# A change to a kernel

A Trainium2 kernel in Tile. Each change is traced through the code before it is run; then its result is given, and at the end why.

## The inputs

From the reference program:

~~~python
D_MODEL = 1024
BATCH = 1
SEQ = 256
DEPTH = 2
CHUNK = 64
Q_BLOCK = 128
EPS = 1e-6
ROPE_THETA = 10000.0
A_HEADS = D_MODEL // 128
A_DK = 64
A_DV = 64
B_HEADS = D_MODEL // 128
B_DH = 64
C_DH = 64
C_DV = 2 * C_DH
C_HEADS = D_MODEL // C_DV
N_GROUPS = 4
EXPERTS_PER_GROUP = 8
TOP_K_IN_GROUP = 2
D_EXPERT = D_MODEL // 2
N_EVEN = (DEPTH + 1) // 2
N_ODD = DEPTH // 2
_EVEN_COLS = (A_HEADS * A_DK, A_HEADS * A_DK, A_HEADS * A_DV, A_HEADS * A_DV,
              B_HEADS * B_DH, B_HEADS * B_DH, B_HEADS * B_DH, B_HEADS)
EVEN_IN = sum(_EVEN_COLS)
EVEN_SPLITS = tuple(int(c) for c in np.cumsum(_EVEN_COLS)[:-1])
EVEN_OUT = A_HEADS * A_DV + B_HEADS * B_DH
ODD_IN = C_HEADS * (2 * C_DH + 2 * C_DH + C_DV)
ODD_OUT = C_HEADS * C_DV
kernel_name = 'hybrid_hgrn2_fox_diffattn_hmoe'
~~~

The reference program's inputs, by name, type and shape:

~~~text
x: float32 [1, 256, 1024]
positions: int32 [1, 256]
hgrn_lb_logits: float32 [2, 512]
norm_mix: float32 [2, 1024]
norm_ffn: float32 [2, 1024]
even_w_in: float32 [1, 1024, 3592]
even_w_out: float32 [1, 1024, 1024]
fox_f_bias: float32 [1, 8]
hgrn_out_norm: float32 [1, 64]
fox_q_norm: float32 [1, 64]
fox_k_norm: float32 [1, 64]
odd_w_in: float32 [1, 1024, 3072]
odd_w_out: float32 [1, 1024, 1024]
diff_q_norm: float32 [1, 64]
diff_k_norm: float32 [1, 64]
diff_lambda_q1: float32 [1, 64]
diff_lambda_k1: float32 [1, 64]
diff_lambda_q2: float32 [1, 64]
diff_lambda_k2: float32 [1, 64]
diff_subln: float32 [1, 128]
moe_router_group: float32 [2, 1024, 4]
moe_router_expert: float32 [2, 4, 1024, 8]
moe_w_gate: float32 [2, 4, 8, 1024, 512]
moe_w_up: float32 [2, 4, 8, 1024, 512]
moe_w_down: float32 [2, 4, 8, 512, 1024]
~~~

## The kernel

This version passes the check below.

~~~python
import math
from contextlib import ExitStack
import concourse.bass as bass
import concourse.tile as tile
from concourse import mybir
from concourse._compat import with_exitstack
F32 = mybir.dt.float32
BF16 = mybir.dt.bfloat16
I32 = mybir.dt.int32
AF = mybir.ActivationFunctionType
ALU = mybir.AluOpType
AX = mybir.AxisListType
PSUM = bass.MemoryType.PSUM
P = 128
D = 1024
S = 256
NT = S // P
KD = D // P
FE = 512
NE = 32
CAP = 32
NEXTRA = 16
EPS = 1e-6
NEG = -1e30
LAMBDA_INIT = 0.8 - 0.6 * math.exp(-0.3)
C_ID, C_TRI, C_CM, C_LVL, C_SEL, C_IOTA = 0, 128, 256, 384, 576, 640
C_P4, C_P8, C_HP, C_KM, C_INV, C_EPS, C_ONE = 896, 900, 908, 910, 912, 944, 945
C_N = 946
def _pi2():
    out, rest = [], 2.0 * math.pi
    for bits in (6.28125,):
        out.append(bits)
        rest -= bits
    for q in (2.0 ** -17, 2.0 ** -27):
        c = math.floor(rest / q) * q
        out.append(c)
        rest -= c
    return out + [rest]
PI2 = _pi2()
V_GM, V_GF, V_LB, V_HG, V_SUB, V_LAM, V_FB = 0, 16, 32, 40, 41, 42, 46
V_FQ, V_FK, V_DQ, V_DK, V_N = 54, 118, 182, 246, 310
@with_exitstack
def hybrid_kernel(ctx: ExitStack, tc: tile.TileContext, x, pos, vec, wr, wbf, const,
                  w_in0, w_out0, w_in1, w_out1, w_gate, w_up, w_down, out, cap=CAP, nring=7):
    nc = tc.nc
    cst = ctx.enter_context(tc.tile_pool(name="cst", bufs=1))
    ring = ctx.enter_context(tc.tile_pool(name="ring", bufs=nring))
    sc = ctx.enter_context(tc.tile_pool(name="sc", bufs=2))
    ps = ctx.enter_context(tc.tile_pool(name="ps", bufs=2, space=PSUM))
    n_small = [0]
    def s4(shape, dt=F32):
        return sc.tile(shape, dt, name="s4", tag="s4", bufs=15)
    def s2(shape, dt=F32):
        return sc.tile(shape, dt, name="s2", tag="s2", bufs=6)
    def sm(shape, dt=F32):
        n_small[0] += 1
        return sc.tile(shape, dt, name=f"sm{n_small[0]}", tag="sm", bufs=16)
    def pa(shape):
        return ps.tile(shape, F32, name="pa", tag="pa", bufs=2)
    def pb(shape):
        return ps.tile(shape, F32, name="pb", tag="pb", bufs=2)
    def pc(shape):
        return ps.tile(shape, F32, name="pc", tag="pc", bufs=2)
    V, A, G, T = nc.vector, nc.scalar, nc.gpsimd, nc.tensor
    h = cst.tile([P, NT, D], F32, name="h")
    for t in range(NT):
        nc.sync.dma_start(out=h[:, t, :], in_=x[t * P:(t + 1) * P, :])
    ct = cst.tile([P, C_N], F32, name="ct")
    nc.scalar.dma_start(out=ct, in_=const)
    vt = cst.tile([P, V_N], F32, name="vt")
    nc.scalar.dma_start(out=vt, in_=vec)
    posi = cst.tile([P, NT], I32, name="posi")
    nc.scalar.dma_start(out=posi, in_=pos)
    wbt = cst.tile([P, KD, 8], F32, name="wbt")
    nc.scalar.dma_start(out=wbt, in_=wbf)
    wrt = cst.tile([P, 2, KD, 36], F32, name="wrt")
    nc.scalar.dma_start(out=wrt, in_=wr)
    ident = ct[:, C_ID:C_ID + P]
    tri = ct[:, C_TRI:C_TRI + P]
    cmask = ct[:, C_CM:C_CM + P]
    sel = ct[:, C_SEL:C_SEL + 64]
    eps = ct[:, C_EPS:C_EPS + 1]
    one = ct[:, C_ONE:C_ONE + 1]
    hpc = ct[:, C_HP:C_HP + 2]
    chunks = []
    def cols(w, n):
        v = w.rearrange("(p k) f -> p k f", k=KD)
        return [(v[:, :, 512 * j:512 * j + 512], KD) for j in n]
    def rows(w):
        v = w.rearrange("(k p) c -> p k c", p=P)
        return [(v[:, 4 * j:4 * j + 4, :], 4) for j in range(2)]
    gate_v = w_gate.rearrange("l g e (p k) f -> (l g e) p k f", k=KD)
    up_v = w_up.rearrange("l g e (p k) f -> (l g e) p k f", k=KD)
    down_v = w_down.rearrange("l g e (p k) f -> (l g e) p k f", k=4)
    def experts(l):
        r = []
        for e in range(NE):
            r += [(gate_v[l * NE + e], KD), (up_v[l * NE + e], KD), (down_v[l * NE + e], 4)]
        return r
    chunks += cols(w_in0, (1, 0, 3, 2, 4, 5, 6)) + rows(w_out0) + experts(0)
    chunks += cols(w_in1, (0, 2, 4, 1, 3, 5)) + rows(w_out1) + experts(1)
    issued = []
    taken = [0]
    def issue():
        if len(issued) < len(chunks):
            src, k = chunks[len(issued)]
            w = ring.tile([P, k, 4096 // k], F32, name="w", tag="w")
            nc.sync.dma_start(out=w, in_=src)
            issued.append(w)
    def take():
        w = issued[taken[0]]
        taken[0] += 1
        return w
    for _ in range(nring):
        issue()
    def rstd_of(dst, ssq, n):
        A.activation(out=dst, in_=ssq, func=AF.Ln, scale=1.0 / n, bias=eps)
        A.activation(out=dst, in_=dst, func=AF.Exp, scale=-0.5)
    def norm_perm():
        us = []
        for t in range(NT):
            junk = s4([P, D])
            ss = sm([P, 1])
            A.activation(out=junk, in_=h[:, t, :], func=AF.Square, accum_out=ss)
            rs = sm([P, 1])
            rstd_of(rs, ss, D)
            u = s4([P, KD, P])
            V.tensor_scalar(out=u, in0=h[:, t, :].rearrange("a (p k) -> a k p", k=KD), scalar1=rs, scalar2=None,
                            op0=ALU.mult)
            us.append(u)
        return us
    def to_uT(us, gain):
        uT = [s4([P, 4, S]) for _ in range(2)]
        for t in range(NT):
            for kh in range(2):
                pt = pb([P, 4, P])
                for k in range(4):
                    T.transpose(out=pt[:, k, :], in_=us[t][:, 4 * kh + k, :], identity=ident)
                V.tensor_tensor(out=uT[kh][:, :, t * P:(t + 1) * P], in0=pt,
                                in1=gain[:, 4 * kh:4 * kh + 4].unsqueeze(2).broadcast_to([P, 4, P]), op=ALU.mult)
        return lambda k, a=0, b=S: uT[k // 4][:, k % 4, a:b]
    def proj_tok(uT, w, t):
        pt = pa([P, 512])
        for k in range(KD):
            T.matmul(out=pt, lhsT=uT(k, t * P, (t + 1) * P), rhs=w[:, k, :], start=k == 0, stop=k == KD - 1)
        return pt
    def proj_T(uT, w, m2):
        pt = pa([P, 2, S])
        for m in range(2):
            c = (2 * m2 + m) * P
            for k in range(KD):
                T.matmul(out=pt[:, m, :], lhsT=w[:, k, c:c + P], rhs=uT(k), start=k == 0, stop=k == KD - 1)
        return pt
    def head_norm(pt):
        pv = pt.rearrange("p (n d) -> p n d", d=64)
        sq = s2([P, 8, 64])
        A.activation(out=sq, in_=pv, func=AF.Square)
        ss = sm([P, 8])
        V.tensor_reduce(out=ss, in_=sq, axis=AX.X, op=ALU.add)
        rs = sm([P, 8])
        rstd_of(rs, ss, 64)
        qn = s2([P, 8, 64])
        V.tensor_tensor(out=qn, in0=pv, in1=rs.unsqueeze(2).broadcast_to([P, 8, 64]), op=ALU.mult)
        return qn
    def transpose_heads(qn, dst, m0, t):
        pt = pb([P, 4, P])
        q2 = qn.rearrange("p n d -> p (n d)")
        for m in range(4):
            T.transpose(out=pt[:, m, :], in_=q2[:, m * P:(m + 1) * P], identity=ident)
        A.copy(out=dst[:, m0:m0 + 4, t * P:(t + 1) * P], in_=pt)
    def scores(qT, kT, m, bias0, bias1):
        pt = pc([P, 2, 512])
        for hp in range(2):
            r = slice(64 * hp, 64 * hp + 64)
            T.matmul(out=pt[:, hp, 0:P], lhsT=qT[r, m, 0:P], rhs=kT[r, m, 0:P], start=True, stop=True)
            T.matmul(out=pt[:, hp, P:P + S], lhsT=qT[r, m, P:S], rhs=kT[r, m, 0:S], start=True, stop=True)
        L = s4([P, 2, 384])
        mx = sm([P, 4])
        for hp in range(2):
            for t in range(NT):
                c = slice(0, P) if t == 0 else slice(P, P + S)
                i = 2 * hp + t
                V.tensor_tensor_reduce(out=L[:, hp, c], in0=pt[:, hp, c], in1=(bias0, bias1)[t](hp), scale=1.0,
                                       scalar=-3e38, op0=ALU.add, op1=ALU.max, accum_out=mx[:, i:i + 1])
        nm = sm([P, 4])
        V.tensor_scalar(out=nm, in0=mx, scalar1=-1.0, scalar2=None, op0=ALU.mult)
        sums = sm([P, 4])
        for hp in range(2):
            for t in range(NT):
                c = slice(0, P) if t == 0 else slice(P, P + S)
                i = 2 * hp + t
                A.activation(out=L[:, hp, c], in_=L[:, hp, c], func=AF.Exp, bias=nm[:, i:i + 1], scale=1.0,
                             accum_out=sums[:, i:i + 1])
        rc = sm([P, 4])
        V.reciprocal(out=rc, in_=sums)
        return L, rc
    def p_transposed(probs):
        pt = pc([P, 2, 512])
        for i, pr in enumerate(probs):
            for b in range(3):
                T.transpose(out=pt[:, i, b * P:(b + 1) * P], in_=pr[:, b * P:(b + 1) * P], identity=ident)
        PT = s4([P, 2, 384])
        A.copy(out=PT[:, 0, :], in_=pt[:, 0, 0:384])
        V.tensor_copy(out=PT[:, 1, :], in_=pt[:, 1, 0:384])
        return PT
    def apply_probs(ot, v0, v1, p0, p1):
        T.matmul(out=ot[:, 0:P], lhsT=v0, rhs=p0[:, 0:P], start=True, stop=True)
        T.matmul(out=ot[:, P:S], lhsT=v0, rhs=p0[:, P:S], start=True, stop=False)
        T.matmul(out=ot[:, P:S], lhsT=v1, rhs=p1, start=False, stop=True)
    def add_out(oT):
        acc = [pc([P, 2, 512]) for _ in range(NT)]
        for k in range(8):
            if k % 4 == 0:
                w = take()
            for t in range(NT):
                for n in range(2):
                    T.matmul(out=acc[t][:, n, :], lhsT=oT(k, t * P, (t + 1) * P),
                             rhs=w[:, k % 4, n * 512:(n + 1) * 512], start=k == 0, stop=k == 7)
            if k % 4 == 3:
                issue()
        for t in range(NT):
            V.tensor_tensor(out=h[:, t, :], in0=h[:, t, :], in1=acc[t].rearrange("p n c -> p (n c)"), op=ALU.add)
    def even():
        us = norm_perm()
        uT = to_uT(us, vt[:, V_GM:V_GM + 8])
        lb = sm([P, 4])
        oml = sm([P, 4])
        m_ = sm([P, 4])
        e2 = sm([P, 2, 4])
        lbl = vt[:, V_LB:V_LB + 8].rearrange("p (r m) -> p r m", r=2)
        V.tensor_tensor(out=m_, in0=lbl[:, 0, :], in1=lbl[:, 1, :], op=ALU.max)
        V.tensor_tensor(out=e2, in0=lbl, in1=m_.unsqueeze(1).broadcast_to([P, 2, 4]), op=ALU.subtract)
        A.activation(out=e2, in_=e2, func=AF.Exp)
        V.tensor_tensor(out=m_, in0=e2[:, 0, :], in1=e2[:, 1, :], op=ALU.add)
        V.reciprocal(out=m_, in_=m_)
        V.tensor_tensor(out=lb, in0=e2[:, 0, :], in1=m_, op=ALU.mult)
        V.tensor_scalar(out=oml, in0=lb, scalar1=-1.0, scalar2=1.0, op0=ALU.mult, op1=ALU.add)
        f = s4([P, 4, S])
        B = s4([P, 4, S])
        q = s4([P, 4, S])
        Aq = s4([P, 4, S])
        Ts = s4([P, 1024])
        flat = lambda a: a.rearrange("p m t -> p (m t)")
        w = take()
        for m2 in range(2):
            pt = proj_T(uT, w, m2)
            for m in range(2):
                mm = 2 * m2 + m
                A.activation(out=f[:, mm, :], in_=pt[:, m, :], func=AF.Sigmoid)
                V.tensor_scalar(out=f[:, mm, :], in0=f[:, mm, :], scalar1=oml[:, mm:mm + 1], scalar2=lb[:, mm:mm + 1],
                                op0=ALU.mult, op1=ALU.add)
                V.tensor_scalar(out=B[:, mm, :], in0=f[:, mm, :], scalar1=-1.0, scalar2=1.0, op0=ALU.mult, op1=ALU.add)
        issue()
        w = take()
        for m2 in range(2):
            pt = proj_T(uT, w, m2)
            c = slice(2 * m2, 2 * m2 + 2)
            A.activation(out=q[:, c, :], in_=pt, func=AF.Sigmoid)
            V.tensor_tensor(out=q[:, c, :], in0=q[:, c, :], in1=pt, op=ALU.mult)
            V.tensor_tensor(out=Aq[:, c, :], in0=q[:, c, :], in1=f[:, c, :], op=ALU.mult)
        issue()
        D32 = s2([P, 2, 8, 32])
        ST0 = s4([P, 4, S])
        ST0b = s4([P, 4, S])
        STh = [ST0, ST0b]
        ST1 = s4([P, 2, 4, P])
        G.memset(D32, 0.0)
        G.memset(ST0, 0.0)
        G.memset(ST0b, 0.0)
        G.memset(ST1, 0.0)
        Tcur = [flat(f)]
        Toff = [0]
        def diag_level(i, lhs, rhs):
            pt = pc([P, 2, 512])
            for m in range(4):
                for t in range(NT):
                    for b in range(4):
                        c = slice(t * P + 32 * b, t * P + 32 * b + 32)
                        for hp in range(2):
                            r = slice(64 * hp, 64 * hp + 64)
                            T.matmul(out=pt[32 * b:32 * b + 32, hp, (2 * m + t) * 32:(2 * m + t) * 32 + 32],
                                     lhsT=lhs[r, m, c], rhs=rhs[r, m, c], start=True, stop=True,
                                     tile_position=(64 * hp, 32 * b))
            mask = ct[:, C_LVL + 32 * i:C_LVL + 32 * i + 32].bitcast(I32)
            for hp in range(2):
                V.copy_predicated(out=D32[:, hp, :, :], mask=mask.unsqueeze(1).broadcast_to([P, 8, 32]),
                                  data=pt[:, hp, 0:256].rearrange("p (x t) -> p x t", t=32))
        def double(hh):
            x_ = 1024 // (2 * hh)
            av = flat(Aq).rearrange("p (x two r) -> p x two r", two=2, r=hh)
            bv = flat(B).rearrange("p (x two r) -> p x two r", two=2, r=hh)
            tv = Tcur[0].rearrange("p (x two) -> p x two", two=2)
            V.tensor_tensor(out=av[:, :, 1, :], in0=av[:, :, 1, :], in1=tv[:, :, 0:1].broadcast_to([P, x_, hh]),
                            op=ALU.mult)
            V.tensor_tensor(out=bv[:, :, 0, :], in0=bv[:, :, 0, :], in1=tv[:, :, 1:2].broadcast_to([P, x_, hh]),
                            op=ALU.mult)
            nt = Ts[:, Toff[0]:Toff[0] + x_]
            Toff[0] += x_
            V.tensor_tensor(out=nt, in0=tv[:, :, 0], in1=tv[:, :, 1], op=ALU.mult)
            Tcur[0] = nt
        def level32():
            pt = pc([P, 2, 512])
            for m in range(4):
                for t in range(NT):
                    for c2 in range(2):
                        c = t * P + 64 * c2
                        for hp in range(2):
                            r = slice(64 * hp, 64 * hp + 64)
                            T.matmul(out=pt[64 * c2:64 * c2 + 32, hp, (2 * m + t) * 32:(2 * m + t) * 32 + 32],
                                     lhsT=B[r, m, c:c + 32], rhs=Aq[r, m, c + 32:c + 64], start=True, stop=True,
                                     tile_position=(64 * hp, 64 * c2))
            for hp in range(2):
                for c2 in range(2):
                    r = slice(64 * c2, 64 * c2 + 32)
                    src = pt[r, hp, 0:256].rearrange("p (m t x) -> p m t x", m=4, t=2)
                    A.copy(out=STh[hp][r, :, 64 * c2 + 32:64 * c2 + 64], in_=src[:, :, 0, :])
                    A.copy(out=ST1[r, hp, :, 64 * c2 + 32:64 * c2 + 64], in_=src[:, :, 1, :])
        def level64():
            pt = pc([P, 2, 512])
            for m in range(4):
                for t in range(NT):
                    c = t * P
                    for hp in range(2):
                        r = slice(64 * hp, 64 * hp + 64)
                        T.matmul(out=pt[0:64, hp, (2 * m + t) * 64:(2 * m + t) * 64 + 64],
                                 lhsT=B[r, m, c:c + 64], rhs=Aq[r, m, c + 64:c + P], start=True, stop=True,
                                 tile_position=(64 * hp, 0))
            for hp in range(2):
                src = pt[0:64, hp, :].rearrange("p (m t x) -> p m t x", m=4, t=2)
                A.copy(out=STh[hp][0:64, :, 64:P], in_=src[:, :, 0, :])
                A.copy(out=ST1[0:64, hp, :, 64:P], in_=src[:, :, 1, :])
        def level128():
            pt = pc([P, 2, 512])
            for m in range(4):
                for hp in range(2):
                    r = slice(64 * hp, 64 * hp + 64)
                    T.matmul(out=pt[:, hp, m * P:(m + 1) * P], lhsT=B[r, m, 0:P], rhs=Aq[r, m, P:S],
                             start=True, stop=True)
            for hp in range(2):
                A.copy(out=STh[hp][:, :, P:S], in_=pt[:, hp, :].rearrange("p (m x) -> p m x", m=4))
        def diag_out():
            for hp in range(2):
                for b in range(4):
                    r = slice(32 * b, 32 * b + 32)
                    src = D32[r, hp, :, :].rearrange("p (m t) x -> p m t x", t=2)
                    G.tensor_copy(out=STh[hp][r, :, 32 * b:32 * b + 32], in_=src[:, :, 0, :])
                    G.tensor_copy(out=ST1[r, hp, :, 32 * b:32 * b + 32], in_=src[:, :, 1, :])
        steps = [lambda: (diag_level(0, B, q), diag_level(1, B, Aq), double(1)),
                 lambda: (diag_level(2, B, Aq), double(2)),
                 lambda: (diag_level(3, B, Aq), double(4)),
                 lambda: (diag_level(4, B, Aq), double(8)),
                 lambda: (diag_level(5, B, Aq), double(16)),
                 lambda: (level32(), double(32)),
                 lambda: (level64(), double(64)),
                 lambda: (level128(), diag_out())]
        g = s4([P, 4, S])
        w = take()
        for m2 in range(2):
            pt = proj_T(uT, w, m2)
            c = slice(2 * m2, 2 * m2 + 2)
            A.activation(out=g[:, c, :], in_=pt, func=AF.Sigmoid)
            V.tensor_tensor(out=g[:, c, :], in0=g[:, c, :], in1=pt, op=ALU.mult)
        issue()
        steps.pop(0)()
        w = take()
        va = s4([P, NT, 512])
        for t in range(NT):
            pt = proj_tok(uT, w, t)
            A.copy(out=va[:, t, :], in_=pt)
        issue()
        steps.pop(0)()
        lf = sm([P, NT, 8])
        pf = pb([P, NT, 8])
        for t in range(NT):
            for k in range(KD):
                T.matmul(out=pf[:, t, :], lhsT=uT(k, t * P, (t + 1) * P), rhs=wbt[:, k, :], start=k == 0,
                         stop=k == KD - 1)
        z = sm([P, NT, 8])
        az = sm([P, NT, 8])
        V.tensor_tensor(out=z, in0=pf, in1=vt[:, V_FB:V_FB + 8].unsqueeze(1).broadcast_to([P, NT, 8]), op=ALU.add)
        V.tensor_scalar(out=az, in0=z, scalar1=-1.0, scalar2=None, op0=ALU.mult)
        V.tensor_tensor(out=az, in0=az, in1=z, op=ALU.min)
        A.activation(out=az, in_=az, func=AF.Exp)
        A.activation(out=az, in_=az, func=AF.Ln, bias=one)
        V.tensor_scalar(out=z, in0=z, scalar1=0.0, scalar2=None, op0=ALU.min)
        V.tensor_tensor(out=lf, in0=az, in1=z, op=ALU.subtract)
        gq = sm([P, 64])
        V.tensor_scalar(out=gq, in0=vt[:, V_FQ:V_FQ + 64], scalar1=0.125, scalar2=None, op0=ALU.mult)
        qT = s4([P, 4, S])
        kT = s4([P, 4, S])
        vb = s4([P, NT, 512])
        late = []
        for w_i, (grow, dst) in enumerate(((gq, qT), (vt[:, V_FK:V_FK + 64], kT))):
            w = take()
            for t in range(NT):
                pt = proj_tok(uT, w, t)
                qn = head_norm(pt)
                G.tensor_tensor(out=qn, in0=qn, in1=grow.unsqueeze(1).broadcast_to([P, 8, 64]), op=ALU.mult)
                late.append(lambda qn=qn, dst=dst, t=t: transpose_heads(qn, dst, 0, t))
                steps.pop(0)()
                if len(late) > 1:
                    late.pop(0)()
            issue()
        w = take()
        for t in range(NT):
            pt = proj_tok(uT, w, t)
            A.copy(out=vb[:, t, :], in_=pt)
            if late:
                late.pop(0)()
            steps.pop(0)()
        issue()
        pcum = pb([8, S])
        T.matmul(out=pcum[:, 0:P], lhsT=lf[:, 0, :], rhs=tri, start=True, stop=True)
        T.matmul(out=pcum[:, P:S], lhsT=lf[:, 0, :], rhs=one.broadcast_to([P, P]), start=True, stop=False)
        T.matmul(out=pcum[:, P:S], lhsT=lf[:, 1, :], rhs=tri, start=False, stop=True)
        ncum = s2([8, S])
        V.tensor_copy(out=ncum, in_=pcum)
        CB0 = s4([P, 8, P])
        CB1 = [s4([P, 4, S]) for _ in range(2)]
        for m2 in range(4):
            pt = pb([P, 2, S])
            for i in range(2):
                hd = 2 * m2 + i
                T.matmul(out=pt[:, i, :], lhsT=ct[0:8, C_ID + hd:C_ID + hd + 1].broadcast_to([8, P]), rhs=ncum,
                         start=True, stop=True)
            hs = slice(2 * m2, 2 * m2 + 2)
            cm = cmask.unsqueeze(1).broadcast_to([P, 2, P])
            dst = CB1[m2 // 2][:, 2 * (m2 % 2):2 * (m2 % 2) + 2, :]
            V.tensor_tensor(out=CB0[:, hs, :], in0=pt[:, :, 0:P], in1=cm, op=ALU.add)
            A.copy(out=dst[:, :, 0:P], in_=pt[:, :, 0:P])
            V.tensor_tensor(out=dst[:, :, P:S], in0=pt[:, :, P:S], in1=cm, op=ALU.add)
        oa = s4([P, 4, S])
        ob = s4([P, 4, S])
        hg = vt[:, V_HG:V_HG + 1]
        def blockones():
            bo = s2([P, 2, 64])
            V.tensor_copy(out=bo[0:64], in_=hpc[0:64].unsqueeze(2).broadcast_to([64, 2, 64]))
            V.tensor_copy(out=bo[64:P], in_=hpc[64:P].unsqueeze(2).broadcast_to([64, 2, 64]))
            return bo.rearrange("p a b -> p (a b)")
        bo = blockones()
        def hgrn_pair(m):
            ot = pb([P, S])
            for hp in range(2):
                r = slice(64 * hp, 64 * hp + 64)
                c = slice((2 * m + hp) * 64, (2 * m + hp) * 64 + 64)
                apply_probs(ot[r], va[:, 0, c], va[:, 1, c], STh[hp][:, m, :], ST1[:, hp, m, :])
            sq = s2([P, S])
            A.activation(out=sq, in_=ot, func=AF.Square)
            V.scalar_tensor_tensor(out=oa[:, m, :], in0=ot, scalar=hg, in1=g[:, m, :], op0=ALU.mult, op1=ALU.mult)
            return sq
        def hgrn_norm(m, sq):
            pn = pb([P, S])
            T.matmul(out=pn, lhsT=bo, rhs=sq, start=True, stop=True)
            rs = s2([P, S])
            rstd_of(rs, pn, 64)
            V.tensor_tensor(out=oa[:, m, :], in0=oa[:, m, :], in1=rs, op=ALU.mult)
        def fox_soft(m):
            L, rc = scores(qT, kT, m, lambda hp: CB0[:, 2 * m + hp, :],
                           lambda hp: CB1[m // 2][:, 2 * (m % 2) + hp, :])
            for hp in range(2):
                for t in range(NT):
                    c = slice(0, P) if t == 0 else slice(P, P + S)
                    i = 2 * hp + t
                    V.tensor_scalar(out=L[:, hp, c], in0=L[:, hp, c], scalar1=rc[:, i:i + 1], scalar2=None,
                                    op0=ALU.mult)
            return L
        def fox_out(m, PT):
            ot = pb([P, S])
            for hp in range(2):
                r = slice(64 * hp, 64 * hp + 64)
                c = slice((2 * m + hp) * 64, (2 * m + hp) * 64 + 64)
                apply_probs(ot[r], vb[:, 0, c], vb[:, 1, c], PT[:, hp, 0:S], PT[:, hp, S:384])
            A.copy(out=ob[:, m, :], in_=ot)
        sqs, Ls, PTs = {}, {}, {}
        for i in range(7):
            if i < 4:
                Ls[i] = fox_soft(i)
                sqs[i] = hgrn_pair(i)
            if 0 <= i - 1 < 4:
                hgrn_norm(i - 1, sqs.pop(i - 1))
                L = Ls.pop(i - 1)
                PTs[i - 1] = p_transposed([L[:, 0, :], L[:, 1, :]])
            if 0 <= i - 2 < 4:
                fox_out(i - 2, PTs.pop(i - 2))
        add_out(lambda k, a, b: (oa, ob)[k // 4][:, k % 4, a:b])
    def odd():
        us = norm_perm()
        uT = to_uT(us, vt[:, V_GM + 8:V_GM + 16])
        lamv = vt[0:64, V_LAM:V_LAM + 4].rearrange("p (a b) -> p a b", b=2)
        pr = sm([64, 2])
        V.tensor_tensor(out=pr, in0=lamv[:, :, 0], in1=lamv[:, :, 1], op=ALU.mult)
        pl = pb([P, 2])
        T.matmul(out=pl, lhsT=ct[0:64, C_ONE:C_ONE + 1].broadcast_to([64, P]), rhs=pr, start=True, stop=True)
        el = sm([P, 2])
        A.activation(out=el, in_=pl, func=AF.Exp)
        nlam = sm([P, 1])
        V.tensor_scalar(out=nlam, in0=el[:, 1:2], scalar1=el[:, 0:1], scalar2=-LAMBDA_INIT, op0=ALU.subtract,
                        op1=ALU.add)
        posf = sm([P, NT])
        V.tensor_copy(out=posf, in_=posi)
        ang = sm([P, NT, 32])
        V.tensor_tensor(out=ang, in0=ct[:, C_INV:C_INV + 32].unsqueeze(1).broadcast_to([P, NT, 32]),
                        in1=posf.unsqueeze(2).broadcast_to([P, NT, 32]), op=ALU.mult)
        turns = sm([P, NT, 32])
        V.tensor_scalar(out=turns, in0=ang, scalar1=1.0 / (2.0 * math.pi), scalar2=None, op0=ALU.mult)
        V.tensor_scalar(out=turns, in0=turns, scalar1=12582912.0, scalar2=None, op0=ALU.add)
        V.tensor_scalar(out=turns, in0=turns, scalar1=12582912.0, scalar2=None, op0=ALU.subtract)
        for c in PI2:
            V.scalar_tensor_tensor(out=ang, in0=turns, scalar=-c, in1=ang, op0=ALU.mult, op1=ALU.add)
        V.tensor_scalar(out=ang, in0=ang, scalar1=3.141592, scalar2=-3.141592, op0=ALU.min, op1=ALU.max)
        sin = sm([P, NT, 32])
        cos = sm([P, NT, 32])
        A.activation(out=sin, in_=ang, func=AF.Sin)
        A.activation(out=cos, in_=ang, func=AF.Sin, scale=0.5)
        V.tensor_tensor(out=cos, in0=cos, in1=cos, op=ALU.mult)
        V.tensor_scalar(out=cos, in0=cos, scalar1=-2.0, scalar2=1.0, op0=ALU.mult, op1=ALU.add)
        tabs = []
        misc = s4([P, 1024])
        for off, sc_ in ((V_DQ, 0.125), (V_DK, 1.0)):
            gr = vt[:, off:off + 64]
            if sc_ != 1.0:
                gs = sm([P, 64])
                V.tensor_scalar(out=gs, in0=gr, scalar1=sc_, scalar2=None, op0=ALU.mult)
                gr = gs
            gv = gr.rearrange("p (a b) -> p a b", a=2).unsqueeze(1).broadcast_to([P, NT, 2, 32])
            cg, sg = (misc[:, 256 * len(tabs) + 128 * i:256 * len(tabs) + 128 * i + 128].rearrange(
                "p (t a d) -> p t a d", t=NT, a=2) for i in range(2))
            G.tensor_tensor(out=cg, in0=gv, in1=cos.unsqueeze(2).broadcast_to([P, NT, 2, 32]), op=ALU.mult)
            G.tensor_tensor(out=sg, in0=gv, in1=sin.unsqueeze(2).broadcast_to([P, NT, 2, 32]), op=ALU.mult)
            tabs.append((cg, sg))
        subl = sm([P, 1])
        V.tensor_scalar(out=subl, in0=vt[:, V_SUB:V_SUB + 1], scalar1=1.0 - LAMBDA_INIT, scalar2=None, op0=ALU.mult)
        bias0 = ct[:, C_KM:C_KM + 2].unsqueeze(2).broadcast_to([P, 2, 64])
        km = misc[:, 512:896].rearrange("p (a b) -> p a b", a=3)
        V.memset(km[:, 1, :], 0.0)
        V.tensor_copy(out=km[:, 0, :].rearrange("p (a b) -> p a b", a=2), in_=bias0)
        V.tensor_copy(out=km[:, 2, :].rearrange("p (a b) -> p a b", a=2), in_=bias0)
        kmf = km.rearrange("p a b -> p (a b)")
        qT = [s4([P, 4, S]) for _ in range(2)]
        kT = [s4([P, 4, S]) for _ in range(2)]
        vv = [s4([P, NT, 512]) for _ in range(2)]
        oT = [s4([P, 4, S]) for _ in range(2)]
        def rope(pt, tab, t):
            qn = head_norm(pt)
            cg, sg = tab
            a = s2([P, 8, 2, 32])
            b = s2([P, 8, 2, 32])
            q4 = qn.rearrange("p n (a d) -> p n a d", a=2)
            qf = qn.rearrange("p n d -> p n d")
            cgt = cg[:, t].rearrange("p a d -> p (a d)").unsqueeze(1).broadcast_to([P, 8, 64])
            sgt = sg[:, t].rearrange("p a d -> p (a d)").unsqueeze(1).broadcast_to([P, 8, 64])
            V.tensor_tensor(out=a.rearrange("p n a d -> p n (a d)"), in0=qf, in1=cgt, op=ALU.mult)
            G.tensor_tensor(out=b.rearrange("p n a d -> p n (a d)"), in0=qf, in1=sgt, op=ALU.mult)
            V.tensor_tensor(out=q4[:, :, 0, :], in0=a[:, :, 0, :], in1=b[:, :, 1, :], op=ALU.subtract)
            G.tensor_tensor(out=q4[:, :, 1, :], in0=a[:, :, 1, :], in1=b[:, :, 0, :], op=ALU.add)
            return qn
        def soft(hd):
            L, rc = scores(qT[hd // 4], kT[hd // 4], hd % 4, lambda hp: kmf[:, 0:P], lambda hp: kmf[:, P:384])
            V.tensor_scalar(out=rc[:, 2:4], in0=rc[:, 2:4], scalar1=nlam, scalar2=None, op0=ALU.mult)
            for t in range(NT):
                c = slice(0, P) if t == 0 else slice(P, P + S)
                G.tensor_scalar(out=L[:, 1, c], in0=L[:, 1, c], scalar1=rc[:, 2 + t:3 + t], scalar2=None,
                                op0=ALU.mult)
                V.scalar_tensor_tensor(out=L[:, 0, c], in0=L[:, 0, c], scalar=rc[:, t:t + 1], in1=L[:, 1, c],
                                       op0=ALU.mult, op1=ALU.add)
            return L
        def head_out(hd, PT, i):
            ot = pb([P, S])
            c = slice((hd % 4) * P, (hd % 4) * P + P)
            v = vv[hd // 4]
            apply_probs(ot, v[:, 0, c], v[:, 1, c], PT[:, i, 0:S], PT[:, i, S:384])
            sq = s2([P, S])
            A.activation(out=sq, in_=ot, func=AF.Square)
            V.tensor_scalar(out=oT[hd // 4][:, hd % 4, :], in0=ot, scalar1=subl, scalar2=None, op0=ALU.mult)
            return sq
        def head_fin(hd, sq):
            pn = pb([P, S])
            T.matmul(out=pn, lhsT=onesm, rhs=sq, start=True, stop=True)
            rs = s2([P, S])
            rstd_of(rs, pn, P)
            o = oT[hd // 4][:, hd % 4, :]
            V.tensor_tensor(out=o, in0=o, in1=rs, op=ALU.mult)
        onesm = misc[:, 896:1024]
        V.memset(onesm, 1.0)
        pending = []
        Ls, PTs, sqs = {}, {}, {}
        def stage(i):
            if i < 4:
                Ls[i] = [soft(2 * i), soft(2 * i + 1)]
            if 0 <= i - 1 < 4:
                PTs[i - 1] = p_transposed([L[:, 0, :] for L in Ls.pop(i - 1)])
            if 0 <= i - 2 < 4:
                PT = PTs.pop(i - 2)
                for j in range(2):
                    hd = 2 * (i - 2) + j
                    head_fin(hd, head_out(hd, PT, j))
        late = []
        for half in range(2):
            for what in range(3):
                w = take()
                for t in range(NT):
                    pt = proj_tok(uT, w, t)
                    if what < 2:
                        qn = rope(pt, tabs[what], t)
                        dst = (qT, kT)[what][half]
                        late.append(lambda qn=qn, dst=dst, t=t: transpose_heads(qn, dst, 0, t))
                    else:
                        A.copy(out=vv[half][:, t, :], in_=pt)
                    if len(late) > 1 or (what == 2 and late):
                        late.pop(0)()
                    if half == 1 and t == 1 and what < 2:
                        stage(what)
                issue()
        for i in range(2, 6):
            stage(i)
        add_out(lambda k, a, b: oT[k // 4][:, k % 4, a:b])
    def moe(l):
        us = norm_perm()
        gain = vt[:, V_GF + 8 * l:V_GF + 8 * l + 8]
        uT = to_uT(us, gain)
        lg = s2([P, NT, 36])
        pl = pa([P, NT, 36])
        for t in range(NT):
            for k in range(KD):
                T.matmul(out=pl[:, t, :], lhsT=uT(k, t * P, (t + 1) * P), rhs=wrt[:, l, k, :], start=k == 0,
                         stop=k == KD - 1)
        V.tensor_copy(out=lg, in_=pl)
        gl = lg[:, :, 0:4]
        b4 = lambda a: a.unsqueeze(2).broadcast_to([P, NT, 4])
        b8 = lambda a: a.unsqueeze(2).broadcast_to([P, NT, 8])
        p4 = ct[:, C_P4:C_P4 + 4].unsqueeze(1).broadcast_to([P, NT, 4])
        p8 = ct[:, C_P8:C_P8 + 8].unsqueeze(1).broadcast_to([P, NT, 8])
        def first_max(src, prio, bb, n):
            m = sm([P, NT])
            V.tensor_reduce(out=m, in_=src, axis=AX.X, op=ALU.max)
            oh = sm([P, NT, n])
            V.tensor_tensor(out=oh, in0=src, in1=bb(m), op=ALU.is_equal)
            V.tensor_tensor(out=oh, in0=oh, in1=prio, op=ALU.mult)
            r = sm([P, NT])
            V.tensor_reduce(out=r, in_=oh, axis=AX.X, op=ALU.max)
            V.tensor_tensor(out=oh, in0=oh, in1=bb(r), op=ALU.is_equal)
            return m, oh
        gm, goh = first_max(gl, p4, b4, 4)
        ge = sm([P, NT, 4])
        V.tensor_tensor(out=ge, in0=gl, in1=b4(gm), op=ALU.subtract)
        A.activation(out=ge, in_=ge, func=AF.Exp)
        pg = sm([P, NT])
        V.tensor_reduce(out=pg, in_=ge, axis=AX.X, op=ALU.add)
        V.reciprocal(out=pg, in_=pg)
        ml = sm([P, NT, 4, 8])
        gohb = goh.unsqueeze(3).broadcast_to([P, NT, 4, 8])
        V.tensor_tensor(out=ml, in0=lg[:, :, 4:36].rearrange("p t (g e) -> p t g e", g=4), in1=gohb, op=ALU.mult)
        sl = sm([P, NT, 8])
        V.tensor_reduce(out=sl, in_=ml.rearrange("p t g e -> p t e g"), axis=AX.X, op=ALU.add)
        smx = sm([P, NT])
        V.tensor_reduce(out=smx, in_=sl, axis=AX.X, op=ALU.max)
        V.tensor_tensor(out=sl, in0=sl, in1=b8(smx), op=ALU.subtract)
        A.activation(out=sl, in_=sl, func=AF.Exp)
        v1, o1 = first_max(sl, p8, b8, 8)
        V.tensor_tensor(out=sl, in0=sl, in1=o1, op=ALU.subtract)
        v2, o2 = first_max(sl, p8, b8, 8)
        sw = sm([P, NT])
        V.tensor_tensor(out=sw, in0=v1, in1=v2, op=ALU.add)
        V.reciprocal(out=sw, in_=sw)
        V.tensor_tensor(out=sw, in0=sw, in1=pg, op=ALU.mult)
        V.tensor_tensor(out=v1, in0=v1, in1=sw, op=ALU.mult)
        V.tensor_tensor(out=v2, in0=v2, in1=sw, op=ALU.mult)
        a8 = sm([P, NT, 8])
        V.tensor_tensor(out=a8, in0=o1, in1=o2, op=ALU.add)
        V.tensor_tensor(out=o1, in0=o1, in1=b8(v1), op=ALU.mult)
        V.tensor_tensor(out=o2, in0=o2, in1=b8(v2), op=ALU.mult)
        V.tensor_tensor(out=o1, in0=o1, in1=o2, op=ALU.add)
        CW = sm([P, NT, 4, 8])
        A_ = sm([P, NT, 4, 8])
        V.tensor_tensor(out=A_, in0=gohb, in1=a8.unsqueeze(2).broadcast_to([P, NT, 4, 8]), op=ALU.mult)
        V.tensor_tensor(out=CW, in0=gohb, in1=o1.unsqueeze(2).broadcast_to([P, NT, 4, 8]), op=ALU.mult)
        Av = A_.rearrange("p t g e -> p t (g e)")
        CWv = CW.rearrange("p t g e -> p t (g e)")
        pr = pb([P, NT, NE])
        T.matmul(out=pr[:, 0, :], lhsT=tri, rhs=Av[:, 0, :], start=True, stop=True)
        T.matmul(out=pr[:, 1, :], lhsT=one.broadcast_to([P, P]), rhs=Av[:, 0, :], start=True, stop=False)
        T.matmul(out=pr[:, 1, :], lhsT=tri, rhs=Av[:, 1, :], start=False, stop=True)
        RA = sm([P, NT, NE])
        V.tensor_tensor(out=RA, in0=pr, in1=Av, op=ALU.mult)
        OH = [s4([P, NE, 32]) for _ in range(NT)]
        for t in range(NT):
            V.tensor_tensor(out=OH[t], in0=RA[:, t, :].unsqueeze(2).broadcast_to([P, NE, 32]),
                            in1=ct[:, C_IOTA:C_IOTA + 32].unsqueeze(1).broadcast_to([P, NE, 32]), op=ALU.is_equal)
        gb = gain.unsqueeze(2)
        def gather(qd):
            xg = s4([P, KD, P])
            for kh in range(2):
                pt = pb([P, 4, P])
                for k in range(4):
                    for t in range(NT):
                        T.matmul(out=pt[:, k, :], lhsT=us[t][:, 4 * kh + k, :], rhs=OH[t][:, 4 * qd:4 * qd + 4, :],
                                 start=t == 0, stop=t == NT - 1)
                V.tensor_tensor(out=xg[:, 4 * kh:4 * kh + 4, :], in0=pt,
                                in1=gb[:, 4 * kh:4 * kh + 4].broadcast_to([P, 4, P]), op=ALU.mult)
            Sm = s2([P, S])
            pt = pb([P, S])
            for t in range(NT):
                ow = s2([P, 4, 32])
                G.tensor_tensor(out=ow, in0=OH[t][:, 4 * qd:4 * qd + 4, :],
                                in1=CWv[:, t, 4 * qd:4 * qd + 4].unsqueeze(2).broadcast_to([P, 4, 32]), op=ALU.mult)
                T.transpose(out=pt[:, t * P:(t + 1) * P], in_=ow.rearrange("p e s -> p (e s)"), identity=ident)
            A.copy(out=Sm, in_=pt)
            return xg, Sm
        def hidden(gp):
            gs = s2([P, 4, P])
            A.copy(out=gs, in_=gp.rearrange("p (f k) -> p k f", k=4))
            tp = pb([P, 4, 64])
            for k in range(4):
                T.matmul(out=tp[:, k, :], lhsT=gs[:, k, :], rhs=sel, start=True, stop=True)
            hid = sc.tile([P, 4, 32], F32, name="hid", tag="hid", bufs=2)
            A.activation(out=hid, in_=tp[:, :, 0:32], func=AF.Silu)
            V.tensor_tensor(out=hid, in0=hid, in1=tp[:, :, 32:64], op=ALU.mult)
            return hid
        y = [pc([P, 2, 512]) for _ in range(NT)]
        cur = gather(0)
        for qd in range(8):
            xg, Sm = cur
            ys = s4([P, D])
            for es in range(4):
                wx = (issued[taken[0]], issued[taken[0] + 1])
                gp = pa([P, 512])
                for kk in range(4):
                    for j in range(4):
                        k = 4 * (j % 2) + kk
                        T.matmul(out=gp[32 * j:32 * j + 32, :], lhsT=xg[:, k, 32 * es:32 * es + 32],
                                 rhs=wx[j // 2][:, k, :], start=kk == 0, stop=kk == 3, tile_position=(0, 32 * j))
                take(), take()
                issue(), issue()
                hid = hidden(gp)
                wd = take()
                dp = pa([P, 256])
                for k in range(4):
                    for j in range(4):
                        T.matmul(out=dp[32 * j:32 * j + 32, :], lhsT=hid[:, k, :], rhs=wd[:, k, 256 * j:256 * j + 256],
                                 start=k == 0, stop=k == 3, tile_position=(0, 32 * j))
                issue()
                for j in range(4):
                    (V.tensor_copy if j % 2 else A.copy)(out=ys[32 * es:32 * es + 32, 256 * j:256 * j + 256],
                                                         in_=dp[32 * j:32 * j + 32, :])
                if es == 2 and qd < 7:
                    cur = gather(qd + 1)
            for t in range(NT):
                for n in range(2):
                    T.matmul(out=y[t][:, n, :], lhsT=Sm[:, t * P:(t + 1) * P], rhs=ys[:, n * 512:(n + 1) * 512],
                             start=qd == 0, stop=qd == 7)
        for t in range(NT):
            for n in range(2):
                c = slice(n * 512, (n + 1) * 512)
                V.tensor_tensor(out=h[:, t, c], in0=h[:, t, c], in1=y[t][:, n, :], op=ALU.add)
                if l == 1:
                    nc.sync.dma_start(out=out[t * P:(t + 1) * P, c], in_=h[:, t, c])
    stages = (even, lambda: moe(0), odd, lambda: moe(1))
    for st in stages:
        st()
def _consts():
    import numpy as np
    c = np.zeros((P, C_N), np.float32)
    i = np.arange(P)
    c[:, C_ID:C_ID + P] = np.eye(P)
    c[:, C_TRI:C_TRI + P] = i[:, None] <= i[None, :]
    c[:, C_CM:C_CM + P] = np.where(i[None, :] <= i[:, None], 0.0, NEG)
    s, t = i % 32, np.arange(32)
    c[:, C_LVL:C_LVL + 32] = s[:, None] == t[None, :]
    for n, hh in enumerate((1, 2, 4, 8, 16)):
        m = ((s[:, None] // (2 * hh) == t[None, :] // (2 * hh)) & (s[:, None] // hh % 2 == 0)
             & (t[None, :] // hh % 2 == 1))
        c[:, C_LVL + 32 * (n + 1):C_LVL + 32 * (n + 2)] = m
    j = np.arange(64)
    c[:, C_SEL:C_SEL + 64] = (i[:, None] // 64 == j[None, :] // 32) & (i[:, None] % 32 == j[None, :] % 32)
    c[:, C_IOTA:C_IOTA + 256] = 1 + np.arange(256)
    c[:, C_P4:C_P4 + 4] = (4, 3, 2, 1)
    c[:, C_P8:C_P8 + 8] = (8, 7, 6, 5, 4, 3, 2, 1)
    c[:64, C_HP] = 1
    c[64:, C_HP + 1] = 1
    c[:64, C_KM + 1] = NEG
    c[:, C_INV:C_INV + 32] = (10000.0 ** (-np.arange(32) / 32)).astype(np.float32)
    c[:, C_EPS] = EPS
    c[:, C_ONE] = 1
    return c
def _layout(inp):
    import numpy as np
    g = lambda n: np.asarray(inp[n])
    v = np.zeros((P, V_N), np.float32)
    for l in range(2):
        v[:, V_GM + 8 * l:V_GM + 8 * l + 8] = g("norm_mix")[l].reshape(P, KD)
        v[:, V_GF + 8 * l:V_GF + 8 * l + 8] = g("norm_ffn")[l].reshape(P, KD)
    v[:, V_LB:V_LB + 8] = g("hgrn_lb_logits").reshape(2, 4, P).transpose(2, 0, 1).reshape(P, 8)
    v[:, V_HG] = np.tile(g("hgrn_out_norm")[0], 2)
    v[:, V_SUB] = g("diff_subln")[0]
    for n, name in enumerate(("q1", "k1", "q2", "k2")):
        v[:64, V_LAM + n] = g("diff_lambda_" + name)[0]
    v[:, V_FB:V_FB + 8] = g("fox_f_bias")[0]
    v[:, V_FQ:V_FQ + 64] = g("fox_q_norm")[0]
    v[:, V_FK:V_FK + 64] = g("fox_k_norm")[0]
    v[:, V_DQ:V_DQ + 64] = g("diff_q_norm")[0]
    v[:, V_DK:V_DK + 64] = g("diff_k_norm")[0]
    wr = np.concatenate([g("moe_router_group"), g("moe_router_expert").transpose(0, 2, 1, 3).reshape(2, D, NE)], 2)
    w0 = g("even_w_in")[0]
    arrays = {
        "x": g("x")[0],
        "pos": g("positions")[0].reshape(NT, P).T,
        "vec": v,
        "wr": wr.reshape(2, P, KD, 36).transpose(1, 0, 2, 3),
        "wbf": w0[:, 3584:3592].reshape(P, KD, 8),
        "const": _consts(),
        "w_in0": w0, "w_out0": g("even_w_out")[0], "w_in1": g("odd_w_in")[0], "w_out1": g("odd_w_out")[0],
        "w_gate": g("moe_w_gate"), "w_up": g("moe_w_up"), "w_down": g("moe_w_down"),
    }
    return {k: np.ascontiguousarray(a) for k, a in arrays.items()}
def kernel(**inputs):
    import concourse.bacc as bacc
    import numpy as np
    from concourse.bass_utils import run_bass_kernel_spmd
    nc = bacc.Bacc("TRN2", target_bir_lowering=False, num_devices=1)
    arrays = _layout(inputs)
    args = [nc.dram_tensor(k, a.shape, mybir.dt.from_np(a.dtype), kind="ExternalInput").ap()
            for k, a in arrays.items()]
    out = nc.dram_tensor("out", (S, D), F32, kind="ExternalOutput").ap()
    with tile.TileContext(nc) as tc:
        hybrid_kernel(tc, *args, out)
    r = run_bass_kernel_spmd(nc, [arrays], core_ids=[0])
    return np.asarray(r.results[0]["out"]).reshape(1, S, D)
~~~

## The check

Each version is built for the chip and then run in the instruction-level simulator with its race detector on. The run must end, and the outputs must be finite and agree with the reference within bounds. A version can fail by a data race, a semaphore race, a deadlock, NaN or inf, wrong values, a read of memory that it has not written, or a refusal by the build. The simulator fills memory that was never written with NaN and refuses most reads of bytes that still belong to an earlier tile. Tile gives a tile its slot at its first write; tiles of one tag take their slots in the order in which the code first writes them, while other ready work may be reordered; a deadlock over slots is found when the kernel is built.

## Change 1, to the kernel above

~~~diff
--- before.py
+++ after.py
@@ -41,7 +41,7 @@
 V_FQ, V_FK, V_DQ, V_DK, V_N = 54, 118, 182, 246, 310
 @with_exitstack
 def hybrid_kernel(ctx: ExitStack, tc: tile.TileContext, x, pos, vec, wr, wbf, const,
-                  w_in0, w_out0, w_in1, w_out1, w_gate, w_up, w_down, out, cap=CAP, nring=7):
+                  w_in0, w_out0, w_in1, w_out1, w_gate, w_up, w_down, out, nring=7):
     nc = tc.nc
     cst = ctx.enter_context(tc.tile_pool(name="cst", bufs=1))
     ring = ctx.enter_context(tc.tile_pool(name="ring", bufs=nring))
@@ -686,6 +686,33 @@
         for t in range(NT):
             V.tensor_tensor(out=OH[t], in0=RA[:, t, :].unsqueeze(2).broadcast_to([P, NE, 32]),
                             in1=ct[:, C_IOTA:C_IOTA + 32].unsqueeze(1).broadcast_to([P, NE, 32]), op=ALU.is_equal)
+        pn = pb([NE, 2])
+        for t in range(NT):
+            T.matmul(out=pn[:, 0:1], lhsT=Av[:, t, :], rhs=one, start=t == 0, stop=t == NT - 1)
+        cnt = sm([NE, 1])
+        V.tensor_copy(out=cnt, in_=pn[:, 0:1])
+        more = sm([NE, S // CAP])
+        V.tensor_scalar(out=more, in0=ct[0:NE, C_IOTA + CAP - 1:C_IOTA + S:CAP], scalar1=cnt, scalar2=None,
+                        op0=ALU.is_lt)
+        xe = sm([NE, 1])
+        V.tensor_reduce(out=xe, in_=more, axis=AX.X, op=ALU.add)
+        T.matmul(out=pn[:, 1:2], lhsT=tri[0:NE, 0:NE], rhs=xe, start=True, stop=True)
+        cs = sm([NE, 1])
+        V.tensor_copy(out=cs, in_=pn[:, 1:2])
+        past = sm([NE, NEXTRA])
+        V.tensor_scalar(out=past, in0=ct[0:NE, C_IOTA:C_IOTA + NEXTRA], scalar1=cs, scalar2=None, op0=ALU.is_gt)
+        px = pb([1, 64])
+        T.matmul(out=px[:, 0:NEXTRA], lhsT=ct[0:NE, C_ONE:C_ONE + 1], rhs=past, start=True, stop=True)
+        T.matmul(out=px[:, NEXTRA:2 * NEXTRA], lhsT=xe, rhs=past, start=True, stop=True)
+        T.matmul(out=px[:, 2 * NEXTRA:2 * NEXTRA + 1], lhsT=ct[0:NE, C_ONE:C_ONE + 1], rhs=xe, start=True, stop=True)
+        tabf = sm([1, 2 * NEXTRA + 1])
+        V.tensor_copy(out=tabf, in_=px[:, 0:2 * NEXTRA + 1])
+        V.tensor_tensor(out=tabf[:, NEXTRA:2 * NEXTRA], in0=ct[0:1, C_IOTA:C_IOTA + NEXTRA],
+                        in1=tabf[:, NEXTRA:2 * NEXTRA], op=ALU.subtract)
+        V.tensor_scalar(out=tabf[:, NEXTRA:2 * NEXTRA], in0=tabf[:, NEXTRA:2 * NEXTRA], scalar1=float(CAP),
+                        scalar2=None, op0=ALU.mult)
+        tab = sm([1, 2 * NEXTRA + 1], I32)
+        V.tensor_copy(out=tab, in_=tabf)
         gb = gain.unsqueeze(2)
         def gather(qd):
             xg = s4([P, KD, P])
@@ -716,9 +743,67 @@
             A.activation(out=hid, in_=tp[:, :, 0:32], func=AF.Silu)
             V.tensor_tensor(out=hid, in0=hid, in1=tp[:, :, 32:64], op=ALU.mult)
             return hid
+        def extra(iv):
+            e = nc.values_load(tab[:, bass.ds(iv, 1)], min_val=0, max_val=NE - 1)
+            off = nc.values_load(tab[:, bass.ds(iv + NEXTRA, 1)], min_val=0, max_val=S - CAP)
+            xg = s4([P, KD, 32])
+            pt = pb([P, KD, 32])
+            oh = s2([P, NT, 32])
+            for t in range(NT):
+                V.tensor_tensor(out=oh[:, t, :], in0=RA[:, t, bass.ds(e, 1)].broadcast_to([P, 32]),
+                                in1=ct[:, bass.ds(off + C_IOTA, 32)], op=ALU.is_equal)
+            for k in range(KD):
+                for t in range(NT):
+                    T.matmul(out=pt[:, k, :], lhsT=us[t][:, k, :], rhs=oh[:, t, :], start=t == 0, stop=t == NT - 1)
+            V.tensor_tensor(out=xg, in0=pt, in1=gb.broadcast_to([P, KD, 32]), op=ALU.mult)
+            pt = pb([32, S])
+            Sm = s2([32, S])
+            for t in range(NT):
+                V.tensor_tensor(out=oh[:, t, :], in0=oh[:, t, :], in1=CWv[:, t, bass.ds(e, 1)].broadcast_to([P, 32]),
+                                op=ALU.mult)
+                T.transpose(out=pt[:, t * P:(t + 1) * P], in_=oh[:, t, :], identity=ident)
+            A.copy(out=Sm, in_=pt)
+            gp = pa([P, 512])
+            wb = [s4([P, D]) for _ in range(2)]
+            for x_, wx in enumerate((w_gate, w_up)):
+                wv = wx.rearrange("l g e d f -> (l g e d) f")[bass.ds(e * D + l * NE * D, D), :]
+                wv = wv.rearrange("(p k) f -> p k f", k=KD)
+                for k2 in range(4):
+                    w = wb[k2 % 2].rearrange("p (k f) -> p k f", k=2)
+                    nc.sync.dma_start(out=w, in_=wv[:, 2 * k2:2 * k2 + 2, :])
+                    for i in range(2):
+                        k = 2 * k2 + i
+                        j = 2 * x_ + k // 4
+                        T.matmul(out=gp[32 * j:32 * j + 32, :], lhsT=xg[:, k, :], rhs=w[:, i, :], start=k % 4 == 0,
+                                 stop=k % 4 == 3, tile_position=(0, 32 * j))
+            hid = hidden(gp)
+            wv = w_down.rearrange("l g e d f -> (l g e d) f")[bass.ds(e * FE + l * NE * FE, FE), :]
+            wv = wv.rearrange("(p k) f -> p k f", k=4)
+            dp = pa([P, 256])
+            for k in range(4):
+                w = wb[k % 2]
+                nc.sync.dma_start(out=w, in_=wv[:, k, :])
+                for j in range(4):
+                    T.matmul(out=dp[32 * j:32 * j + 32, :], lhsT=hid[:, k, :], rhs=w[:, 256 * j:256 * j + 256],
+                             start=k == 0, stop=k == 3, tile_position=(0, 32 * j))
+            ys = s4([32, D])
+            for j in range(4):
+                V.tensor_copy(out=ys[:, 256 * j:256 * j + 256], in_=dp[32 * j:32 * j + 32, :])
+            for t in range(NT):
+                for n in range(2):
+                    po = pb([P, 512])
+                    T.matmul(out=po, lhsT=Sm[:, t * P:(t + 1) * P], rhs=ys[:, n * 512:(n + 1) * 512], start=True,
+                             stop=True)
+                    V.tensor_tensor(out=h[:, t, n * 512:(n + 1) * 512], in0=h[:, t, n * 512:(n + 1) * 512], in1=po,
+                                    op=ALU.add)
         y = [pc([P, 2, 512]) for _ in range(NT)]
         cur = gather(0)
         for qd in range(8):
+            if qd == 4:
+                n_extra = nc.values_load(tab[:, 2 * NEXTRA:2 * NEXTRA + 1], min_val=0, max_val=NEXTRA)
+                with tc.If(n_extra > 0):
+                    with tc.For_i(0, n_extra, 1) as iv:
+                        extra(iv)
             xg, Sm = cur
             ys = s4([P, D])
             for es in range(4):
~~~

### Trace

1. The diff, hunk by hunk.
- Hunk 1 drops the unused argument `cap`.
- Hunk 2 adds the overflow table in `moe`: PSUM tiles `pn` [32,2] and `px` [1,64] (tag pb), seven tiles of tag sm (`cnt`, `more`, `xe`, `cs`, `past`, `tabf`, `tab`), six matmuls.
- Hunk 3a adds `extra(iv)`: two `values_load` of `tab`; s4 tiles `xg`, `wb[0]`, `wb[1]`, `ys`; s2 tiles `oh`, `Sm` and `gs` (from `hidden`); a tile `hid` of tag hid (from `hidden`); pb tiles `pt`, `pt`, `tp`, four `po`; pa tiles `gp`, `dp`; DMAs at dynamic DRAM offsets; a read and write of `h`.
- Hunk 3b runs `extra` at `qd == 4` inside `tc.If` and `tc.For_i`.

2. Hunk 1. The body never names `cap`, and `kernel` passes only `*args, out`. Nothing moves.

3. sm slots (bufs=16). Tiles in `moe` in write order: 1-4 `ss`, `rs` twice; 5-7 `gm`, `goh`, `r`; 8 `ge`; 9 `pg`; 10 `ml`; 11 `sl`; 12 `smx`; 13-15 `v1`, `o1`, `r`; 16-18 `v2`, `o2`, `r`; 19 `sw`; 20 `a8`; 21 `A_`; 22 `CW`; 23 `RA`; 24-30 the new seven. Can the new tiles starve? When `cnt` is written, every reader of tiles 1-20 precedes it on VectorE or is upstream of it. `A_` ends at the `pn` matmuls. The long-lived tiles are `CW`, `RA` and `tab`. The expert loop takes no sm tile. At most ten of 16 are held, and the next stage takes slots from the free pool.

4. Accumulation in `pn`, one bank, quadrant 0. Column 0: `start=t == 0`, two matmuls, out [32,1] from lhsT [128,32] and rhs [128,1]. The later `start=True` on column 1 clears the bank's bits. The Trainium skill, PSUM — Partial Sum Buffer, states that such a matmul clears bits and not data. Column 0 is finished, and it is copied to `cnt` before `xe` can exist, so nothing is lost. In `px` three single matmuls write columns 0:16, 16:32 and 32; `tabf` reads `px[:, 0:33]`, all written. Columns 33:64 are never read.

5. Table values. `C_IOTA + CAP - 1` = 671, stop 896, step 32: columns 671 to 895, eight values 32, 64, ..., 256, matching `more` [32, 8]. `xe` = number of thresholds below `cnt`: cnt 16 gives 0, 33 gives 1, 65 gives 2. `tri[i,j] = i <= j` makes `cs` the inclusive prefix sum. `past[e,j] = (j+1 > cs[e])`. Example: expert 3 has xe 1, expert 10 has xe 2. Then cs is 0 for e<3, 1 for 3..9, 3 from 10.
- iv 0: e = 3, sum of xe·past = 0, off = (1-0)·32 = 32.
- iv 1: e = 10, sum = 1, off = (2-1)·32 = 32.
- iv 2: e = 10, off = (3-1)·32 = 64.

n_extra = 3. Entries from n_extra on give e = 32, out of range, but the loop stops before them. With 512 assignments the sum of xe is below 512/32 = 16. The largest off is 224 = S - CAP, and `ct[:, ds(off + 640, 32)]` ends at column 896, the end of the iota. The values are exact integers, so the copy to I32 is exact.

6. Does the extra work alter a result that passed? The main path covers ranks 1..32. The extra path covers ranks off+1..off+32 and adds contributions the earlier version dropped. If no expert exceeds 32 tokens, n_extra = 0 and the block is skipped. With a mean of 16 per expert this is the likely case; the data is not printed.

7. Slots inside the block, which is scheduled as one unit. What lives across it, and is a slot left?
- s4 (15): `us` ×2, `OH` ×2, `xg` of `gather(4)`, possibly `ys` of qd 3; `uT` ended at the router. Six held, four wanted.
- s2 (6): `Sm` of qd 4 and possibly of qd 3; `lg` is dead. Inside `oh`, `Sm`, `gs`: five at most.
- pa (2): `gp` and `dp` of qd 3 have all readers before the block. Inside, `gp` ends at `A.copy(out=gs…)`, then `dp`.
- pb (2): no tile crosses. Order inside: `pt` read into `xg`, `pt` read into `Sm`, `tp` read into `hid`, four `po`. Each has readers that need no later pb tile.
- pc: `y[0]`, `y[1]` cross and are not touched.
- ring: seven tiles wait for qd 4; `extra` does not `take`.

PSUM stays at 2 + 2 + 4 = 8 banks: `pt` [128,8,32] is 1 KiB, `po` 2 KiB. SBUF tag sizes do not grow: `wb` 4 KiB, `oh` 256 B, `tab` 132 B. No cycle forms.

8. The open groups in `y`. They start at qd 0 and stop at qd 7, with the block in between. The same PSUM page limits a first matmul's clearing to its own bank. The block writes pa and pb banks only, so the bits of `y` hold.

9. Groups in `extra`. `pt[:, k, :]`: for each k, t 0 starts and t 1 adds before k+1 starts; finished columns keep their data. `gp`: gate k 0..3 goes to j 0, k 4..7 to j 1, up to j 2 and 3, each in its own quadrant. This equals the main loop's `k = 4 * (j % 2) + kk`, `wx[j // 2]`, which `sel` sums. `dp`: four quadrants, each started at k 0, [32,256] each.

10. Weights. Gate rows start at (l·32 + e)·1024, with `(p k)` and k=8 as in `gate_v`; the last start is 63·1024 of 65536 rows. Down rows start at (l·32 + e)·512. `wb[k2 % 2]` is rewritten at k2 2 after the matmuls of k2 0 read it. These are accesses to one tile, whose write-after-read Tile tracks. Every read follows a DMA of the full tile.

11. First writes and legality. `oh[:, t, :]` is written for both t before the matmuls, and scaled in place after them. The transposes give [32,128] into `pt[32,256]`, both halves written. `ys` [32,1024] is filled by four copies from `dp` quadrants 0..3 to partitions 0..31, one PSUM input each. `V.tensor_tensor` on `h` has one PSUM input. The `oh` instructions have both SBUF inputs at partition 0. The dynamic offsets `ds(e, 1)` and `ds(off + C_IOTA, 32)` move along the free dimension in fp32 elements. Whether the builder accepts register offsets on both VectorE inputs and `values_load` with a dynamic slice is not in the printed lines; the Trainium skill does not say.

12. `h` is updated in the block while `y` is pending. Its earlier readers are in `norm_perm`, and `us` holds the normalised copy, so routing does not see the update. The final `h + y` and the output DMA come after the block and depend on the same tile.

13. Weighing. No step reached a certain fault. The indices stay in range, slots suffice, and no open group shares a bank and quadrant with a new start. The remaining risk lies in the build of the dynamic block: registers, dynamic operands, and tags shared across the `If`. The riskiest new access is `ct[:, bass.ds(off + C_IOTA, 32)]`, closed by `max_val=S - CAP`, which ends it at column 896. The forecast is a pass.

Verdict before the run: it passes the check (chance of passing: 62 in 100).

### Result

The version passed the check.

## Why change 1 passed

A near version deadlocked:

~~~text
DeadlockException: Deadlock detected!
Tile s4_2534 (needed by I-2493, BassTileConditionalBlock from kernel.py::803) is waiting for a slot of tag 's4' (without tag= or offset=, a tile's tag is its name) of pool 'sc' (bufs=15); only 5 of that tag's slots are held (by s4_1300, s4_1308, s4_1415, s4_1416, s4_2391), but this control-flow block can't start until as many are free as its body uses.
Tile w_2666 (needed by I-2667, InstDMACopy from kernel.py::108) is waiting for a slot of tag 'w' (without tag= or offset=, a tile's tag is its name) of pool 'ring' (bufs=7); all of that tag's slots are held by w_2331, w_2354, w_2356, w_2385, w_2438, w_2440, w_2469.
[cut]
~~~

From that version to this one:

~~~diff
--- before.py
+++ after.py
@@ -765,9 +765,10 @@
             A.copy(out=Sm, in_=pt)
             gp = pa([P, 512])
+            wb = [s4([P, D]) for _ in range(2)]
             for x_, wx in enumerate((w_gate, w_up)):
                 wv = wx.rearrange("l g e d f -> (l g e d) f")[bass.ds(e * D + l * NE * D, D), :]
                 wv = wv.rearrange("(p k) f -> p k f", k=KD)
                 for k2 in range(4):
-                    w = s4([P, 2, 512])
+                    w = wb[k2 % 2].rearrange("p (k f) -> p k f", k=2)
                     nc.sync.dma_start(out=w, in_=wv[:, 2 * k2:2 * k2 + 2, :])
                     for i in range(2):
@@ -781,5 +782,5 @@
             dp = pa([P, 256])
             for k in range(4):
-                w = s4([P, D])
+                w = wb[k % 2]
                 nc.sync.dma_start(out=w, in_=wv[:, k, :])
                 for j in range(4):
~~~

The tight place is the `s4` tag at the `tc.If` block. The rule comes from the message: "this control-flow block can't start until as many are free as its body uses". Five of the 15 slots are held across the block, likely both `us`, both `OH` and the `xg` of `gather(4)`. Their readers come after the block, so at most 10 slots can be free.

The near version took a fresh tile per weight load: `w = s4([P, 2, 512])` 2 × 4 = 8 times and `w = s4([P, D])` 4 times. With `xg` and `ys` that makes 14 tiles against 10 free slots, so I-2493 never starts. The wait of w_2666 follows from this, since the readers of the seven ring tiles likely stand behind the block. The deadlock is found at build, so no program reaches a chip.

Here `wb = [s4([P, D]) for _ in range(2)]` serves all 12 loads, and the body takes 4 tiles. Tile orders each reload after the matmuls that read the earlier contents.

The message does not say how "uses" is counted. The body takes 7 pb tiles with `bufs=2` and builds, so the count is likely capped at the tag's size, and no pb tile crosses the block.

The trace in hindsight. Step 7 decided it: "Six held, four wanted" is a safe upper count, and the near version's message shows five held. It did not state that the slots must be free before the block starts. Step 13 listed tags shared across the `If` among the risks but named the iota slice as the riskiest access, while the near run points to the `s4` count.

Step 11 rested on unprinted builder behaviour; the result settles that the build accepts the register offsets and the dynamic `values_load`. Step 6 guessed that `n_extra` is 0. No run shows its value, so `extra`, traced in steps 9 and 10, may not have run, and the `e` and `off` entries of step 5's table may not have been used.

To carry over. When a change puts tile allocations inside `tc.If` or `tc.For_i`, count per tag the tiles the body takes, Python loops unrolled and the count capped at `bufs` as the pb tag suggests, and compare with `bufs` minus the tiles that stay live across the block.
